# A change to a kernel

A Trainium2 kernel in Tile for eight cores. Each change is traced through the code before it is run; then its result is given, and at the end why.

## The inputs

From the reference program:

~~~python
D_MODEL = 1024
BATCH = 1
SEQ = 1024
DEPTH = 1
HEAD_DIM = 64
ATTN_WIDTH = D_MODEL // 2
N_ATTN_HEADS = ATTN_WIDTH // HEAD_DIM
N_KV_HEADS = 2
GQA_GROUP = N_ATTN_HEADS // N_KV_HEADS
KV_WIDTH = N_KV_HEADS * HEAD_DIM
N_BRANCH = 3
MLP_WIDTH = D_MODEL - ATTN_WIDTH
MLP_GROUP_DIM = 64
N_MLP_GROUPS = MLP_WIDTH // MLP_GROUP_DIM
MIX_WIDTH = ATTN_WIDTH + MLP_WIDTH
IN_SIZES = (ATTN_WIDTH, KV_WIDTH, KV_WIDTH, KV_WIDTH, KV_WIDTH, KV_WIDTH, KV_WIDTH,
            N_BRANCH * N_ATTN_HEADS, MLP_WIDTH, MLP_WIDTH)
IN_WIDTH = sum(IN_SIZES)
CMP_LEN = 32
CMP_STRIDE = 16
CMP_HIDDEN = 256
SLC_LEN = 64
SLC_TOPK = 16
WINDOW = 512
QBLK = 64
CHUNK = 128
D_FF = -(-8 * D_MODEL // (3 * 256)) * 256
ALPHA = (2.0 * DEPTH) ** 0.25
BETA = (8.0 * DEPTH) ** -0.25
LN_EPS = 1e-5
NEG = -1e30
FORCED_SCORE = 1e6
kernel_name = "hymba_nsa_gmlp_deepnorm_adaln"
_first_inputs = setup_float32
_narrow_inputs = setup_float32
~~~

The reference program's inputs, by name, type and shape, before any split over the cores:

~~~text
x: bfloat16 [1, 1024, 1024]
c: bfloat16 [1, 1024]
w_ada: bfloat16 [1, 1024, 6144]
b_ada: bfloat16 [1, 6144]
w_in: bfloat16 [1, 1024, 2328]
cmp_pos: bfloat16 [1, 2, 32, 64]
cmp_w1: bfloat16 [1, 2, 2048, 256]
cmp_w2: bfloat16 [1, 2, 256, 64]
vn_g: bfloat16 [1, 512]
vn_b: bfloat16 [1, 512]
w_s: bfloat16 [1, 8, 128, 128]
b_s: bfloat16 [1, 8, 128]
out_g: bfloat16 [1, 1024]
w_o: bfloat16 [1, 1024, 1024]
ln1_g: bfloat16 [1, 1024]
ln1_b: bfloat16 [1, 1024]
w1: bfloat16 [1, 1024, 2816]
w3: bfloat16 [1, 1024, 2816]
w2: bfloat16 [1, 2816, 1024]
ln2_g: bfloat16 [1, 1024]
ln2_b: bfloat16 [1, 1024]
~~~

## The kernel

This version passes the check below.

~~~python
from contextlib import ExitStack
import numpy as np
import ml_dtypes
import concourse.bass as bass
from concourse import libnrt, mybir
G = [list(range(8))]
BF = mybir.dt.bfloat16
F32 = mybir.dt.float32
ACT = mybir.ActivationFunctionType
ALU = mybir.AluOpType
AX = mybir.AxisListType
ALPHA = 2.0 ** 0.25
EPS = 1e-5
NEG = -1e30
P = 128
FF = 2816
NF = 22
NA = 3
def input_shard_spec():
    m = ("core_a", "core_b", "hbm")
    return {
        "x": (None, m, None),
        "c": (None, m),
        "w_ada": (None, m, None),
        "vn_g": (None, m),
        "vn_b": (None, m),
        "w_s": (None, m, None, None),
        "b_s": (None, m, None),
    }
def _aug_tables():
    pos = np.arange(1024)
    q = np.zeros((8, 4, 1024), np.float32)
    for r in range(8):
        q[r, 2:4] = 2.0 ** -(r + 1)
    k = np.zeros((2, 4, 1024), np.float32)
    k[0, 0] = 1
    k[1, 1] = 1
    k[:, 2] = (pos // 8) * 8
    k[:, 3] = pos % 8
    ce = 16 * np.arange(64) + 31
    c = np.zeros((33, 64), np.float32)
    c[2] = (ce // 8) * 8
    c[3] = ce % 8
    c[32] = 1
    return [t.astype(ml_dtypes.bfloat16) for t in (q, k, c)]
def gather_plan(parity, chip):
    phys = [libnrt.logical_to_physical_core_id(8 * chip + r, parity, trn_type="TRN2") for r in range(8)]
    root = libnrt.PhysicalAddress.from_phys(phys[0])
    return [(root, libnrt.get_dma_mask_from_physical(p, phys[0])) for p in phys]
def kernel(tc, ins, outs):
    nc = tc.nc
    out = outs[0]
    V, S, PE, GP, SP = nc.vector, nc.scalar, nc.tensor, nc.gpsimd, nc.sync
    qtab, ktab, ctab = _aug_tables()
    qtab_d = nc.inline_tensor(qtab, name="qtab")
    ktab_d = nc.inline_tensor(ktab, name="ktab")
    ctab_d = nc.inline_tensor(ctab, name="ctab")
    w_in = ins["w_in"][0].rearrange("(k p) f -> p k f", p=P)
    w1v = ins["w1"][0].rearrange("(k p) f -> p k f", p=P)
    w3v = ins["w3"][0].rearrange("(k p) f -> p k f", p=P)
    w2v = ins["w2"][0].rearrange("(k p) f -> p k f", p=P)
    es = ExitStack()
    with es:
        keep = es.enter_context(tc.sbuf_pool(name="keep", bufs=1))
        psum = es.enter_context(tc.psum_pool(name="psum", bufs=1))
        def T(pool, shape, dt, name, **kw):
            return pool.tile(list(shape), dt, name=name, **kw)
        def big(shape=(P, 1024), dt=F32):
            return T(psum, shape, dt, "big", bufs=2)
        def sm(shape, dt=F32):
            return T(psum, shape, dt, "sm", bufs=4)
        def broadcast(pairs, pat, kind):
            with tc.collective(replica_groups=G, shared_outs=[o for o, _, _ in pairs], sems=len(pairs)) as cc:
                todo = []
                for (o, i, pt), sem in zip(pairs, cc.sems):
                    inc = cc.remote_dma_broadcast_einops(o, i, remote_sem=sem, **{kind: pt or pat})
                    todo.append((sem, inc, o))
                for sem, inc, o in todo:
                    cc.wait_inc(sem, inc, acquire=[o])
        w1 = T(keep, [P, 8, FF], BF, "w1")
        w3 = T(keep, [P, 8, FF], BF, "w3")
        wo = T(keep, [P, 8, 1024], BF, "wo")
        xTm = T(keep, [P, 8, P], BF, "xTm")
        ident = T(keep, [P, P], BF, "ident")
        yall = T(keep, [P, 8, P], BF, "yall")
        ln2gr = T(keep, [1, 1024], BF, "ln2gr")
        ln2br = T(keep, [P, 1024], BF, "ln2br")
        hA = T(keep, [P, 8], F32, "hA")
        hB = T(keep, [P, 8], F32, "hB")
        g1a = T(keep, [P, 8], F32, "g1a")
        g2a = T(keep, [P, 8], F32, "g2a")
        colT = T(keep, [P, 72], F32, "colT")
        mhalf = T(keep, [P, 8], F32, "mhalf")
        onesm = T(keep, [P, P], BF, "onesm")
        negm = T(keep, [P, 1], BF, "negm")
        ones1 = T(keep, [P, P], BF, "ones1")
        dumr = T(keep, [P, 1], F32, "dumr")
        epsa = T(keep, [P, 1], F32, "epsa")
        attn_stack = ExitStack()
        attn = attn_stack.enter_context(tc.sbuf_pool(name="attn", bufs=1, side="right"))
        early_stack = ExitStack()
        early = early_stack.enter_context(tc.sbuf_pool(name="early", bufs=1))
        xT = [T(early, [P, 8, 4, P], BF, f"xT{i}") for i in range(2)]
        xs = T(early, [P, 1024], BF, "xs")
        cdup = xs
        wA = T(early, [P, 8, 256], BF, "wA")
        wAs = T(early, [P, 8, 256], BF, "wAs")
        wB = T(early, [P, 8, 259], BF, "wB")
        wad1 = T(early, [P, 2048], BF, "wad1")
        wad2 = T(early, [P, 4096], BF, "wad2")
        ccol = T(early, [P, 1], BF, "ccol")
        cT = T(early, [P, 1], BF, "cT")
        cth = T(early, [P, 1], F32, "cth")
        rows = T(early, [48, P], BF, "rows")
        rows2 = T(early, [24, P], BF, "rows2")
        modA = T(early, [P, 16], F32, "modA")
        modB = T(early, [P, 32], F32, "modB")
        modgA = T(early, [P, 8, 16], F32, "modgA")
        modgB = T(early, [P, 8, 32], F32, "modgB")
        ms1 = T(early, [P, 16], F32, "ms1")
        ms2 = T(early, [P, 32], F32, "ms2")
        sc1 = T(early, [P, 8], F32, "sc1")
        sh1 = T(early, [P, 8], BF, "sh1")
        tsc = T(early, [P, 8], F32, "tsc")
        biasA = T(early, [P, 3], F32, "biasA")
        browB = T(early, [P, 259], BF, "browB")
        cw1 = T(early, [P, 16, P], BF, "cw1")
        cw2 = T(early, [P, 2, 2, 64], BF, "cw2")
        posr = T(early, [16, P], BF, "posr")
        posT = T(early, [P, 16], F32, "posT")
        hid = T(early, [P, 64], BF, "hid")
        hida = T(early, [P, 8, 64], BF, "hida")
        hsel = T(early, [P, 4, 64], BF, "hsel")
        wsn = T(early, [P, P], BF, "wsn")
        tri01 = T(early, [P, P], BF, "tri01")
        wsT = T(attn, [P, P], BF, "wsT")
        qT = T(attn, [P, 1024], BF, "qT")
        ksT = T(attn, [P, 1024], BF, "ksT")
        kwT = T(attn, [P, 1024], BF, "kwT")
        kcT = T(attn, [P, 64], BF, "kcT")
        VV = T(attn, [P, 8, 2, 65], BF, "VV")
        vc1 = T(attn, [64, 65], BF, "vc1")
        maskd = T(attn, [P, P], BF, "maskd")
        maskdT = T(attn, [P, P], BF, "maskdT")
        maskf = T(attn, [P, P], BF, "maskf")
        maskfT = T(attn, [P, P], BF, "maskfT")
        maskc = T(attn, [P, 8, 64], BF, "maskc")
        maskcT = T(attn, [64, 1024], BF, "maskcT")
        uvg = T(attn, [P, 8, 131], BF, "uvg")
        ge = T(attn, [P, 8, P], F32, "ge")
        gate = T(attn, [P, 8, 3], F32, "gate")
        nm = T(attn, [P, 8, 2], BF, "nm")
        mc = T(attn, [P, 8], BF, "mc")
        vn = T(attn, [P, 8, 64], BF, "vn")
        sq = T(attn, [P, 8, 64], F32, "sq")
        Ym = T(attn, [P, 8, 64], F32, "Ym")
        Yc = T(attn, [P, 8, 64], F32, "Yc")
        Yn = T(attn, [P, 8, P], BF, "Yn")
        yT = T(attn, [P, 8, P], BF, "yT")
        ptc = T(attn, [64, 1024], BF, "ptc")
        outg = T(attn, [P, 1], BF, "outg")
        outgf = T(attn, [P, 1], F32, "outgf")
        bsc = T(attn, [P, 1], BF, "bsc")
        vngr = T(attn, [P, 64], BF, "vngr")
        vnbr = T(attn, [P, 64], BF, "vnbr")
        bst = T(attn, [P, 8, 6], F32, "bst")
        bmv = T(attn, [P, 8, 2], F32, "bmv")
        brs = T(attn, [P, 8], F32, "brs")
        ss = T(attn, [P, 16], F32, "ss")
        dum = T(attn, [P, 1], F32, "dum")
        ET = mybir.EngineType
        es.enter_context(tc.manual_schedule(engines={ET.PE, ET.Activation, ET.DVE, ET.SP}))
        S.dma_start(out=ccol[:], in_=ins["c"][0:1].rearrange("o t -> t o"))
        SP.dma_start(out=xs[:], in_=ins["x"][0])
        SP.dma_start(out=wad1[:], in_=ins["w_ada"][0, :, 0:2048])
        SP.dma_start(out=rows[:], in_=ins["b_ada"][0].rearrange("(k p) -> k p", p=P))
        pid = SP.partition_id()
        pidv = V.partition_id()
        off_q = pid * 64
        kvh = pid // 4
        unit_c = (pid // 2) % 2
        half = pid % 2
        def sel(t, fill, pattern, cm, base=0, op=ALU.is_ge):
            GP.affine_select(out=t, in_=t, pattern=pattern, compare_op=op, fill=fill, base=base, channel_multiplier=cm)
        V.memset(ident[:], 1.0)
        sel(ident[:], 0.0, [[-1, P]], 1, op=ALU.is_equal)
        V.memset(dum[:], 0.0)
        S.activation(dum[:], dum[:], ACT.Gelu_apprx_tanh)
        def win(dst, off):
            SP.dma_start(out=dst, in_=w_in[:, :, bass.ds(off, dst.shape[-1])])
        win(wA[:, :, 128:192], 1024 + kvh * 64)
        win(wA[:, :, 192:256], 512 + unit_c * 128 + kvh * 64)
        win(wA[:, :, 0:64], off_q)
        win(wA[:, :, 64:128], 768 + kvh * 64)
        V.memset(mhalf[:], -0.5)
        V.memset(onesm[:], 1.0 / 1024)
        V.memset(negm[:], -1.0 / 1024)
        V.memset(ones1[:], 0.0)
        V.memset(ones1[0:1], 1.0)
        V.memset(browB[:], 0.0)
        V.memset(epsa[:], EPS / ALPHA ** 2)
        eps64 = T(keep, [P, 1], F32, "eps64")
        V.memset(eps64[:], 64 * EPS)
        V.memset(maskd[:], 0.0)
        V.memset(maskdT[:], 0.0)
        V.memset(maskf[:], 0.0)
        V.memset(maskfT[:], 0.0)
        V.memset(tri01[:], 1.0)
        V.memset(maskc[:], 0.0)
        V.memset(maskcT[:], 0.0)
        def flip(src, rows_, cols):
            pt = sm([cols, rows_], BF)
            PE.transpose(pt[:], src, ident[0:rows_, 0:rows_])
            return pt
        S.activation(cth[:], ccol[:], ACT.Tanh, scale=0.5)
        V.tensor_scalar(cth[:], cth[:], 0.5, 0.5, ALU.mult, ALU.add)
        V.tensor_tensor(cT[:], cth[:], ccol[:], ALU.mult)
        ptx = sm([P, 8, P], BF)
        for k in range(8):
            PE.transpose(ptx[:, k, :], xs[:, k * P:(k + 1) * P], ident[:])
        V.tensor_copy(xTm[:, 0:4], ptx[:, 0:4])
        V.tensor_copy(xTm[:, 4:8], ptx[:, 4:8])
        pm = sm([P, 16])
        for t in range(16):
            PE.matmul(pm[:, t:t + 1], lhsT=wad1[:, t * P:(t + 1) * P], rhs=cT[:], start=True, stop=True)
        V.tensor_copy(modA[:], pm[:])
        for t in (qT, ksT, kwT, kcT):
            V.memset(t[64:128], 0.0)
        broadcast([(modgA[:], modA[:], "R p j -> S p R j"), (xT[0][:], xTm[:, 0:4], None), (xT[1][:], xTm[:, 4:8], None)],
                  "R p k t -> S p R k t", "repeat")
        pc = flip(rows[:], 48, P)
        V.tensor_copy(colT[:, 0:48], pc[:])
        def warm(n):
            pw = sm([P, 512])
            for _ in range(n):
                PE.matmul(pw[:], lhsT=ident[:], rhs=xTm[:, 0:4, :], start=True, stop=True)
        warm(14)
        sel(maskd[:], NEG, [[-1, P]], 1)
        sel(maskf[:], NEG, [[1, P]], -1, base=-1)
        sel(maskdT[:], NEG, [[1, P]], -1)
        sel(maskfT[:], NEG, [[-1, P]], 1, base=-1)
        sel(tri01[:], 0.0, [[1, P]], -1)
        sel(maskc[:], NEG, [[128, 8], [-16, 64]], 1, base=-31)
        V.memset(maskc[:, :, 63:64], NEG)
        sel(maskcT[:], NEG, [[1, 1024]], -16, base=-31)
        sel(maskcT[:], NEG, [[0, 1024]], -1, base=62)
        posv = ins["cmp_pos"][0].rearrange("c (h l) d -> c h l d", h=2)
        cw1v = ins["cmp_w1"][0].rearrange("c (h l d) f -> c h d l f", h=2, d=64)
        for hh in range(2):
            SP.dma_start(out=posr[:, 64 * hh:64 * hh + 64], in_=posv[bass.ds(unit_c, 1), hh])
        SP.dma_start(out=qT[64:68, :], in_=qtab_d[bass.ds(pid, 1), :, :])
        for i, n in enumerate(("ln1_g", "ln1_b", "ln2_g")):
            SP.dma_start(out=rows2[8 * i:8 * i + 8], in_=ins[n][0].rearrange("(k p) -> k p", p=P))
        win(wB[:, :, 0:64], 896 + kvh * 64)
        win(wB[:, :, 64:128], 1152 + kvh * 64)
        win(wB[:, :, 128:192], 1304 + off_q)
        win(wB[:, :, 192:256], 1816 + off_q)
        win(wB[:, :, 256:259], 1280 + pid * 3)
        SP.dma_start(out=ksT[64:68, :], in_=ktab_d[0])
        SP.dma_start(out=kwT[64:68, :], in_=ktab_d[1])
        for hh in range(2):
            SP.dma_start(out=cw1[64 * hh:64 * hh + 64], in_=cw1v[bass.ds(unit_c, 1), hh, :, :, bass.ds(half * 128, 128)])
        SP.dma_start(out=cw2[:], in_=ins["cmp_w2"][0].rearrange("c (h p) d -> p c h d", p=P))
        SP.dma_start(out=kcT[64:97, :], in_=ctab_d[:])
        SP.dma_start(out=wsn[:], in_=ins["w_s"][0, 0])
        SP.dma_start(out=bsc[:], in_=ins["b_s"][0].rearrange("o t -> t o"))
        SP.dma_start(out=vngr[:], in_=ins["vn_g"][0:1].broadcast_to([P, 64]))
        SP.dma_start(out=vnbr[:], in_=ins["vn_b"][0:1].broadcast_to([P, 64]))
        for hh in range(2):
            SP.dma_start(out=outg[64 * hh:64 * hh + 64], in_=ins["out_g"][0:1, bass.ds(512 * hh + off_q, 64)].rearrange("o t -> t o"))
        bulk = []
        def bulk_load(o, i, after=None):
            d = SP.dma_start(out=o, in_=i)
            dep = mybir.DependencyInfo(mybir.DependencyClass.Sync, mybir.DependencyReason.DATA)
            if len(bulk) >= 2:
                tc.add_manual_dep(d.ins, bulk[-2].ins.name, dep, reason="pace")
            if after is not None:
                tc.add_manual_dep(d.ins, after.ins.name, dep, reason="gate")
            bulk.append(d)
        bulk_load(wad2[:], ins["w_ada"][0, :, 2048:6144])
        wov = ins["w_o"][0].rearrange("(h s p) f -> h p s f", h=2, p=64)
        for hh in range(2):
            bulk_load(wo[64 * hh:64 * hh + 64], wov[hh])
        bulk_load(ln2gr[:], ins["ln2_g"][:])
        bulk_load(ln2br[:], ins["ln2_b"][0:1].broadcast_to([P, 1024]))
        GATE = 7
        for i in range(GATE):
            o = i * 256
            bulk_load(w1[:, :, o:o + 256], w1v[:, :, o:o + 256])
            bulk_load(w3[:, :, o:o + 256], w3v[:, :, o:o + 256])
        V.memset(VV[:, :, :, 64:65], 1.0)
        V.memset(vc1[:, 64:65], 1.0)
        V.tensor_reduce(ms1[:], modgA[:].rearrange("p r t -> p t r"), AX.X, ALU.add)
        V.scalar_tensor_tensor(sc1[:], ms1[:, 8:16], 1.0, colT[:, 8:16], ALU.add, ALU.add)
        V.tensor_tensor(sh1[:], ms1[:, 0:8], colT[:, 0:8], ALU.add)
        for k in range(8):
            if k % 4 == 3:
                S.activation(wAs[:, k, :], wA[:, k, :], ACT.Copy, scale=sc1[:, k:k + 1])
            else:
                V.tensor_scalar(wAs[:, k, :], wA[:, k, :], sc1[:, k:k + 1], None, ALU.mult)
        pb = sm([P, 3])
        for k in range(8):
            PE.matmul(pb[:, 0:1], lhsT=wA[:, k, 0:128], rhs=sh1[:, k:k + 1], start=(k == 0), stop=(k == 7))
        for k in range(8):
            PE.matmul(pb[:, 1:2], lhsT=wA[:, k, 128:256], rhs=sh1[:, k:k + 1], start=(k == 0), stop=(k == 7))
        for k in range(8):
            PE.matmul(pb[0:64, 2:3], lhsT=wA[:, k, 192:256], rhs=sh1[:, k:k + 1], start=(k == 0), stop=(k == 7))
        V.tensor_copy(biasA[:, 0:2], pb[:, 0:2])
        V.tensor_copy(biasA[0:64, 2:3], pb[0:64, 2:3])
        V.tensor_copy(biasA[64:128, 2:3], pb[64:128, 1:2])
        accs = {(0, 1): sm([P, 512]), (0, 0): sm([P, 512]), (1, 1): big((P, 2, 512))[:, 0, :], (1, 0): big((P, 2, 512))[:, 0, :]}
        def projA(kh, tt, hh):
            for k4 in range(4):
                k = kh * 4 + k4
                PE.matmul(accs[tt, hh][:, :], lhsT=wAs[:, k, tt * 128:tt * 128 + 128], rhs=xT[kh][:, 4 * hh:4 * hh + 4, k4, :],
                          start=(k == 0), stop=(k == 7))
        for tt in (0, 1):
            for hh in (1, 0):
                projA(0, tt, hh)
        for hh in (1, 0):
            projA(1, 0, hh)
        pp = flip(posr[:], 16, P)
        V.tensor_scalar(posT[:], pp[:], biasA[:, 2:3], None, ALU.add)
        pbb = sm([1, 259])
        for k in range(8):
            PE.matmul(pbb[:], lhsT=sh1[:, k:k + 1], rhs=wB[:, k, :], start=(k == 0), stop=(k == 7))
        for hh in (1, 0):
            projA(1, 1, hh)
        for hh in (1, 0):
            pa = accs[0, hh]
            cs = slice(hh * 512, hh * 512 + 512)
            V.tensor_scalar(qT[0:64, cs], pa[0:64], biasA[0:64, 0:1], 0.125, ALU.add, ALU.mult)
            S.activation(ksT[0:64, cs], pa[64:128], ACT.Identity, bias=biasA[64:128, 0:1])
        S.copy(browB[0:1], pbb[:])
        for k in range(8):
            V.tensor_scalar(wB[:, k, :], wB[:, k, :], sc1[:, k:k + 1], None, ALU.mult)
        V.memset(cdup[64:128, 1008:1024], 0.0)
        for hh in (1, 0):
            pa = accs[1, hh]
            cs = slice(hh * 512, hh * 512 + 512)
            S.activation(kwT[0:64, cs], pa[0:64], ACT.Identity, bias=biasA[0:64, 1:2])
            V.tensor_tensor(cdup[0:64, cs].rearrange("p (m l) -> p m l", l=16), pa[64:128].rearrange("p (m l) -> p m l", l=16),
                            posT[0:64].unsqueeze(1).to_broadcast([64, 32, 16]), ALU.add)
            lo = 0 if hh else 16
            n = 512 - lo
            V.tensor_tensor(cdup[64:128, hh * 512 + lo - 16:hh * 512 + 496].rearrange("p (m l) -> p m l", l=16),
                            pa[64:128, lo:512].rearrange("p (m l) -> p m l", l=16),
                            posT[64:128].unsqueeze(1).to_broadcast([64, n // 16, 16]), ALU.add)
        def proj_uv(j):
            pb = sm([P, 2, 131])
            for t in range(2):
                i = 2 * j + t
                PE.matmul(pb[:, t, :], lhsT=ones1[:], rhs=browB[:, 128:259], start=True, stop=False)
                for k in range(8):
                    PE.matmul(pb[:, t, :], lhsT=xT[k // 4][:, i, k % 4, :], rhs=wB[:, k, 128:259], start=False, stop=(k == 7))
            S.copy(uvg[:, 2 * j:2 * j + 2, :], pb[:])
        def proj_val(j, half):
            if half == 0:
                pvs[j] = sm([P, 4, 2, 64])
            pb = pvs[j]
            for t in (2 * half, 2 * half + 1):
                i = 4 * j + t
                PE.matmul(pb[:, t], lhsT=ones1[:], rhs=browB[:, 0:128], start=True, stop=False)
                for k in range(8):
                    PE.matmul(pb[:, t], lhsT=xT[k // 4][:, i, k % 4, :], rhs=wB[:, k, 0:128], start=False, stop=(k == 7))
            if half == 1:
                S.copy(VV[:, 4 * j:4 * j + 4, :, 0:64], pb[:])
        pvs = {}
        def branches(i):
            return ((ksT, 0), (kwT, max(0, i - 4)))
        def maxima(i, b):
            qs = slice(i * P, (i + 1) * P)
            ps = big((P, 2, 512))
            flat = ps[:].rearrange("p a b -> p (a b)")
            for bb in ((0, 1) if i < 4 else (b,)):
                kT, lo = branches(i)[bb]
                n = i + 1 - lo
                dst = ps[:, bb, :] if i < 4 else flat
                def blk(c0, c1, mk):
                    PE.matmul(dst[:, c0 * P:c1 * P], lhsT=qT[0:96, qs], rhs=kT[0:96, (lo + c0) * P:(lo + c1) * P], start=True, stop=mk is None)
                    if mk is not None:
                        PE.matmul(dst[:, c0 * P:c1 * P], lhsT=ident[:], rhs=mk[:], start=False, stop=True)
                c = 0
                if bb == 1 and i >= 4:
                    blk(0, 1, maskf)
                    c = 1
                while c < n - 1:
                    c1 = min(n - 1, (c // 4 + 1) * 4)
                    blk(c, c1, None)
                    c = c1
                blk(n - 1, n, maskd)
            if i >= 4:
                V.tensor_reduce(nm[:, i, b:b + 1], flat[:, 0:n * P], AX.X, ALU.max, negate=True)
            else:
                V.tensor_reduce(nm[:, i, :], ps[:, :, 0:(i + 1) * P], AX.X, ALU.max, negate=True)
        def max_rows(h):
            pmt = sm([P, 512])
            for kk in range(4):
                PE.matmul(pmt[64:66, kk * P:(kk + 1) * P], lhsT=nm[:, 4 * h + kk, :], rhs=ident[:], start=True, stop=True)
            S.copy(qT[64:66, h * 512:h * 512 + 512], pmt[64:66, :])
        V.tensor_scalar(outgf[:], outg[:], 8.0, None, ALU.mult)
        def gelu_half(h):
            t4 = slice(4 * h, 4 * h + 4)
            S.activation(ge[:, t4], uvg[:, t4, 0:128], ACT.Gelu_apprx_tanh)
            S.activation(gate[:, t4], uvg[:, t4, 128:131], ACT.Tanh, scale=0.5)
        def norm_stats():
            V.tensor_scalar(gate[:], gate[:], 0.5, 0.5, ALU.mult, ALU.add)
            for h in (1, 0):
                t4 = slice(4 * h, 4 * h + 4)
                for i in range(4 * h, 4 * h + 4):
                    V.bn_stats(bst[:, i, :], ge[:, i, 64:128])
                for i in range(4 * h, 4 * h + 4):
                    V.bn_aggr(bmv[:, i, :], bst[:, i, :])
                V.tensor_scalar(brs[:, t4], bmv[:, t4, 1], EPS, None, ALU.add)
                GP.tensor_tensor(brs[:, t4], brs[:, t4], mhalf[:, 0:4], ALU.pow)
        def norm_apply(h):
            t4 = slice(4 * h, 4 * h + 4)
            for i in range(4 * h, 4 * h + 4):
                V.tensor_scalar(vn[:, i, :], ge[:, i, 64:128], bmv[:, i, 0:1], brs[:, i:i + 1], ALU.subtract, ALU.mult)
            V.tensor_tensor(vn[:, t4], vn[:, t4], vngr[:].unsqueeze(1).to_broadcast([P, 4, 64]), ALU.mult)
            V.tensor_tensor(vn[:, t4], vn[:, t4], vnbr[:].unsqueeze(1).to_broadcast([P, 4, 64]), ALU.add)
        def compressed_keys():
            pk = sm([64, 2, 64])
            for hf in range(2):
                PE.matmul(pk[:, 0, :], lhsT=cw2[:, 0, hf, :], rhs=hsel[:, hf, :], start=(hf == 0), stop=(hf == 1))
            for hf in range(2):
                PE.matmul(pk[:, 1, :], lhsT=hsel[:, 2 + hf, :], rhs=cw2[:, 1, hf, :], start=(hf == 0), stop=(hf == 1))
            V.tensor_copy(kcT[0:64, :], pk[:, 0, :])
            V.tensor_copy(vc1[:, 0:64], pk[:, 1, :])
        def pick_hidden():
            V.tensor_copy(hsel[:], hida[:, bass.ds((pidv // 4) * 4, 4), :])
        def compressed_max():
            pcs = sm([P, 8, 64])
            for i in range(8):
                PE.matmul(pcs[:, i, :], lhsT=qT[:, i * P:(i + 1) * P], rhs=kcT[:], start=True, stop=False)
                PE.matmul(pcs[:, i, :], lhsT=ident[:], rhs=maskc[:, i, :], start=False, stop=True)
            V.tensor_reduce(mc[:], pcs[:], AX.X, ALU.max, negate=True)
        def compressed_rows():
            for hh in range(2):
                pmt = sm([P, 512])
                for kk in range(4):
                    i = hh * 4 + kk
                    PE.matmul(pmt[96:97, kk * P:(kk + 1) * P], lhsT=mc[:, i:i + 1], rhs=ident[:], start=True, stop=True)
                S.copy(qT[96:97, hh * 512:hh * 512 + 512], pmt[96:97, :])
        def compressed_scores():
            pst = big()
            for hh in range(2):
                cs = slice(hh * 512, hh * 512 + 512)
                PE.matmul(pst[0:64, cs], lhsT=kcT[:], rhs=qT[:, cs], start=True, stop=False)
                PE.matmul(pst[0:64, cs], lhsT=ident[0:64, 0:64], rhs=maskcT[:, cs], start=False, stop=True)
            S.activation(ptc[:], pst[0:64, :], ACT.Exp)
        coc = T(attn, [P, 8], F32, "coc")
        def compressed_values():
            sel(gate[:, 0, 0:1], 0.0, [[0, 1]], 1, base=-31)
            for hh in range(2):
                t4 = slice(hh * 4, hh * 4 + 4)
                poc = sm([P, 4, 65])
                for kk in range(4):
                    i = hh * 4 + kk
                    PE.matmul(poc[:, kk, :], lhsT=ptc[:, i * P:(i + 1) * P], rhs=vc1[:], start=True, stop=True)
                V.reciprocal(coc[:, t4], poc[:, :, 64])
                V.tensor_tensor(coc[:, t4], coc[:, t4], gate[:, t4, 0], ALU.mult)
                V.tensor_tensor(Yc[:, t4], poc[:, :, 0:64], coc[:, t4].unsqueeze(2).to_broadcast([P, 4, 64]), ALU.mult)
        def mod2_columns():
            V.tensor_reduce(ms2[:], modgB[:].rearrange("p r t -> p t r"), AX.X, ALU.add)
            V.tensor_tensor(ms2[:], ms2[:], colT[:, 16:48], ALU.add)
            V.tensor_scalar(g1a[:], ms2[:, 0:8], 1.0, 1.0 / ALPHA, ALU.add, ALU.mult)
            V.tensor_scalar(g2a[:], ms2[:, 24:32], 1.0, 1.0 / ALPHA, ALU.add, ALU.mult)
            V.tensor_scalar(tsc[:], ms2[:, 16:24], 1.0, None, ALU.add)
            V.tensor_tensor(hA[:], colT[:, 48:56], tsc[:], ALU.mult)
            V.tensor_tensor(hB[:], colT[:, 56:64], tsc[:], ALU.mult)
            V.tensor_tensor(hB[:], hB[:], ms2[:, 8:16], ALU.add)
        def scoresT(unit):
            i, bs = unit
            qs = slice(i * P, (i + 1) * P)
            ps = big((P, 2, 512) if len(bs) == 2 else (P, 1024))
            pt = T(attn, [P, 2, 512] if len(bs) == 2 else [P, 1024], BF, "pt", bufs=4)
            for b in bs:
                kT, lo = branches(i)[b]
                n = i + 1 - lo
                dst = ps[:, b, :] if len(bs) == 2 else ps
                for c in range(n):
                    mk = maskdT if c == n - 1 else (maskfT if b == 1 and i >= 4 and c == 0 else None)
                    sl = slice(c * P, (c + 1) * P)
                    PE.matmul(dst[:, sl], lhsT=kT[0:96, (lo + c) * P:(lo + c + 1) * P], rhs=qT[0:96, qs], start=True, stop=mk is None)
                    if mk is not None:
                        PE.matmul(dst[:, sl], lhsT=ident[:], rhs=mk[:], start=False, stop=True)
            if len(bs) == 2:
                S.activation(pt[:, :, 0:(i + 1) * P], ps[:, :, 0:(i + 1) * P], ACT.Exp)
            else:
                S.activation(pt[:, 0:n * P], ps[:, 0:n * P], ACT.Exp)
            return pt
        pos_ = {}
        def weigh(unit, pt):
            i, bs = unit
            if i // 2 not in pos_:
                pos_[i // 2] = sm([P, 2, 2, 65])
            po = pos_[i // 2]
            for b in bs:
                lo = branches(i)[b][1]
                n = i + 1 - lo
                src = pt[:, b, :] if len(bs) == 2 else pt
                for c in range(n):
                    PE.matmul(po[:, i % 2, b, :], lhsT=src[:, c * P:(c + 1) * P], rhs=VV[:, lo + c, b, :], start=(c == 0), stop=(c == n - 1))
        def mix(j, last=False):
            po = pos_[j]
            t2 = slice(2 * j, 2 * j + 2)
            co = T(attn, [P, 2, 2], F32, "co", bufs=2)
            V.reciprocal(co[:], po[:, :, :, 64])
            V.tensor_tensor(co[:], co[:], gate[:, t2, 1:3], ALU.mult)
            for b in range(2):
                for kk in range(2):
                    y = Yc[:, 2 * j + kk]
                    V.scalar_tensor_tensor(y, po[:, kk, b, 0:64], co[:, kk, b:b + 1], y, ALU.mult, ALU.add)
            pr = T(attn, [P, 2, 64], F32, "pr", bufs=2)
            if last:
                for kk in range(2):
                    S.activation(pr[:, kk], Yc[:, 2 * j + kk], ACT.Square, accum_out=ss[:, 2 * j + kk:2 * j + kk + 1])
                S.activation(ss[:, t2], ss[:, t2], ACT.Abs_reciprocal_sqrt, bias=eps64[:])
            else:
                V.tensor_tensor(pr[:], Yc[:, t2], Yc[:, t2], ALU.mult)
                V.tensor_reduce(ss[:, t2], pr[:], AX.X, ALU.add)
                V.tensor_scalar(ss[:, t2], ss[:, t2], 64 * EPS, None, ALU.add)
                GP.tensor_tensor(ss[:, t2], ss[:, t2], mhalf[:, 0:2], ALU.pow)
        def yn(j):
            t2 = slice(2 * j, 2 * j + 2)
            V.tensor_tensor(Yn[:, t2, 0:64], Yc[:, t2], ss[:, t2].unsqueeze(2).to_broadcast([P, 2, 64]), ALU.mult)
        def flip_y(j, *engs):
            py = sm([P, 2, P], BF)
            for kk in range(2):
                PE.transpose(py[:, kk, :], Yn[:, 2 * j + kk, :], ident[:])
            n = 2 // len(engs)
            for q, eng in enumerate(engs):
                dst, src = yT[:, 2 * j + q * n:2 * j + q * n + n], py[:, q * n:q * n + n]
                if eng is S:
                    S.activation(dst, src, ACT.Copy, scale=outgf[:])
                else:
                    V.tensor_scalar(dst, src, outgf[:], None, ALU.mult)
        def spatial():
            pg = sm([P, 8, 64])
            PE.matmul(pg[:], lhsT=wsT[:], rhs=vn[:], start=True, stop=True)
            V.scalar_tensor_tensor(Ym[:], pg[:], bsc[:], ge[:, :, 0:64], ALU.add, ALU.mult)
            GP.tensor_tensor(sq[:], Ym[:], Ym[:], ALU.mult)
        def spatial_norm():
            V.tensor_reduce(ss[:, 8:16], sq[:], AX.X, ALU.add)
            V.tensor_scalar(ss[:, 8:16], ss[:, 8:16], 64 * EPS, None, ALU.add)
            GP.tensor_tensor(ss[:, 8:16], ss[:, 8:16], mhalf[:], ALU.pow)
        def spatial_out():
            GP.tensor_tensor(Yn[:, :, 64:128], Ym[:], ss[:, 8:16].unsqueeze(2).to_broadcast([P, 8, 64]), ALU.mult)
        def compress_unit():
            ph = sm([P, 64])
            cv = cdup[:].rearrange("p (m l) -> p m l", l=16)
            for l in range(16):
                PE.matmul(ph[:], lhsT=cw1[:, l, :], rhs=cv[:, :, l], start=(l == 0), stop=(l == 15))
            S.activation(hid[:], ph[:], ACT.Gelu_apprx_tanh)
            broadcast([(hida[:], hid[:], None)], "R p n -> S p R n", "repeat")
        def second_modulation():
            pm2 = sm([P, 32])
            for t in range(32):
                PE.matmul(pm2[:, t:t + 1], lhsT=wad2[:, t * P:(t + 1) * P], rhs=cT[:], start=True, stop=True)
            V.tensor_copy(modB[:], pm2[:])
            broadcast([(modgB[:], modB[:], None)], "R p j -> S p R j", "repeat")
            pw = flip(wsn[:], P, P)
            V.tensor_tensor(wsT[:], pw[:], tri01[:], ALU.mult)
            pl = flip(rows2[:], 24, P)
            V.tensor_copy(colT[:, 48:72], pl[:])
        units = []
        for i in range(7, -1, -1):
            units += [(i, (0, 1))] if i < 4 else [(i, (0,)), (i, (1,))]
        pts = {}
        def U(u):
            pts[u] = scoresT(units[u])
        def W(u):
            weigh(units[u], pts.pop(u))
        proj_uv(3)
        maxima(7, 0)
        proj_uv(2)
        compress_unit()
        maxima(7, 1)
        maxima(6, 0)
        proj_uv(1)
        maxima(6, 1)
        maxima(5, 0)
        proj_uv(0)
        gelu_half(1)
        gelu_half(0)
        S.activation(dum[:], dum[:], ACT.Exp)
        maxima(5, 1)
        maxima(4, 0)
        pick_hidden()
        maxima(4, 1)
        proj_val(1, 0)
        second_modulation()
        max_rows(1)
        proj_val(1, 1)
        compressed_keys()
        U(0)
        compressed_max()
        norm_stats()
        proj_val(0, 0)
        U(1)
        maxima(3, 0)
        norm_apply(1)
        proj_val(0, 1)
        compressed_rows()
        U(2)
        W(0)
        norm_apply(0)
        compressed_scores()
        W(1)
        maxima(2, 0)
        U(3)
        spatial()
        W(2)
        compressed_values()
        maxima(1, 0)
        U(4)
        W(3)
        maxima(0, 0)
        spatial_norm()
        U(5)
        W(4)
        max_rows(0)
        mix(3)
        U(6)
        W(5)
        U(7)
        spatial_out()
        W(6)
        U(8)
        W(7)
        U(9)
        yn(3)
        W(8)
        mix(2)
        U(10)
        W(9)
        U(11)
        S.activation(dumr[:], epsa[:], ACT.Abs_reciprocal_sqrt)
        W(10)
        mix(1, True)
        flip_y(3, S)
        yn(2)
        W(11)
        mix(0, True)
        flip_y(2, S)
        yn(1)
        warm(2)
        flip_y(1, V)
        yn(0)
        warm(2)
        flip_y(0, V, S)
        warm(6)
        broadcast([(yall[:], yT[:], None)], "R p S t -> S p R t", "rearrange")
        early_stack.close()
        late = early_stack.enter_context(tc.sbuf_pool(name="late", bufs=1))
        w2 = T(late, [P, NF, 1024], BF, "w2")
        attn_stack.close()
        ffn = attn_stack.enter_context(tc.sbuf_pool(name="ffn", bufs=1, side="right"))
        zT = T(ffn, [P, 8, P], BF, "zT")
        zq = T(ffn, [P, 8, P], BF, "zq")
        zA = T(ffn, [P, 8, 130], BF, "zA")
        pms = big((P, 2, 512))
        pmean, pe2 = pms[:, 0, 0:P], pms[:, 1, 0:P]
        first = None
        mod2_columns()
        V.tensor_copy(zA[:, :, 128], hA[:])
        V.tensor_copy(zA[:, :, 129], hB[:])
        def stat1(o):
            PE.matmul(pmean, lhsT=onesm[:], rhs=zT[:, o, :], start=(o == 0), stop=(o == 7))
            PE.matmul(pe2, lhsT=onesm[:], rhs=zq[:, o, :], start=(o == 0), stop=(o == 7))
        for o in range(8):
            px = sm([P, P])
            for r in range(8):
                m = PE.matmul(px[:], lhsT=wo[:, r, o * P:(o + 1) * P], rhs=yall[:, r, :], start=(r == 0), stop=(r == 7))
                first = first or m
            V.scalar_tensor_tensor(zT[:, o, :], px[:], g1a[:, o:o + 1], xTm[:, o, :], ALU.mult, ALU.add)
            S.activation(zq[:, o, :], zT[:, o, :], ACT.Square)
            V.tensor_scalar(zA[:, o, 0:P], zT[:, o, :], hA[:, o:o + 1], None, ALU.mult)
            if o > 1:
                stat1(o - 2)
        stat1(6)
        pabs = [big((P, 2, 512))]
        def early(j, b, k):
            j0 = j % NA
            PE.matmul(pabs[-1][:, b, j0 * 130:j0 * 130 + 130], lhsT=(w1, w3)[b][:, k, j * P:(j + 1) * P], rhs=zA[:, k, :], start=(k == 0), stop=(k == 7))
        def early_rest(js):
            for j in js:
                for b in range(2):
                    for k in range(8):
                        early(j, b, k)
        for b in range(2):
            for k in range(7):
                early(0, b, k)
        stat1(7)
        for b in range(2):
            early(0, b, 7)
        early_rest(range(1, NA))
        for i in range(GATE, 11):
            o = i * 256
            bulk_load(w1[:, :, o:o + 256], w1v[:, :, o:o + 256], after=first if i == GATE else None)
            bulk_load(w3[:, :, o:o + 256], w3v[:, :, o:o + 256], after=first if i == GATE else None)
        for o in (0, 512, 256, 768):
            bulk_load(w2[:, :, o:o + 256], w2v[:, :, o:o + 256])
        var = T(ffn, [P, P], F32, "var")
        mb = T(ffn, [P, P], BF, "mb")
        rsb = T(ffn, [P, P], BF, "rsb")
        S.activation(var[:], pmean, ACT.Square)
        S.activation(mb[:], pmean, ACT.Copy, scale=-1.0)
        V.tensor_tensor(var[:], pe2, var[:], ALU.subtract)
        S.activation(rsb[:], var[:], ACT.Abs_reciprocal_sqrt, bias=epsa[:])
        zc = T(ffn, [P, 8, P], BF, "zc")
        h2 = T(ffn, [P, 8, P], BF, "h2")
        x1 = T(ffn, [P, 8, P], BF, "x1")
        V.tensor_tensor(zc[:], zT[:], mb[:].unsqueeze(1).to_broadcast([P, 8, P]), ALU.add)
        for hh in range(2):
            t4 = slice(4 * hh, 4 * hh + 4)
            V.tensor_tensor(zc[:, t4], zc[:, t4], rsb[:].unsqueeze(1).to_broadcast([P, 4, P]), ALU.mult)
            for k in range(4 * hh, 4 * hh + 4):
                if k % 4 == 3:
                    S.activation(h2[:, k, :], zc[:, k, :], ACT.Identity, scale=hA[:, k:k + 1], bias=hB[:, k:k + 1])
                else:
                    V.tensor_scalar(h2[:, k, :], zc[:, k, :], hA[:, k:k + 1], hB[:, k:k + 1], ALU.mult, ALU.add)
        gT = T(ffn, [P, NF, P], BF, "gT")
        pabs.append(big((P, 2, 512)))
        early_rest(range(NA, 2 * NA))
        for e in range(2):
            cor = T(ffn, [P, 2, NA, 2], F32, "cor", bufs=2)
            ta = T(ffn, [P, 2, NA, P], F32, "ta", bufs=2)
            sga = T(ffn, [P, NA, P], F32, "sga", bufs=2)
            pabv = pabs[e][:, :, 0:NA * 130].rearrange("p b (j n) -> p b j n", n=130)
            V.tensor_copy(cor[:], pabv[:, :, :, 128:130])
            for b in range(2):
                for j in range(NA):
                    V.scalar_tensor_tensor(ta[:, b, j], mb[:], cor[:, b, j, 0:1], pabv[:, b, j, 0:P], ALU.mult, ALU.add)
            for b in range(2):
                V.tensor_tensor(ta[:, b], ta[:, b], rsb[:].unsqueeze(1).to_broadcast([P, NA, P]), ALU.mult)
                for j in range(NA):
                    if b == 0:
                        S.activation(sga[:, j], ta[:, 0, j], ACT.Silu, bias=cor[:, 0, j, 1:2])
                    else:
                        V.scalar_tensor_tensor(gT[:, e * NA + j], ta[:, 1, j], cor[:, 1, j, 1:2], sga[:, j], ALU.add, ALU.mult)
        for f0 in range(2 * NA, NF, 4):
            n = min(4, NF - f0)
            pab = big((P, 2, 512))
            for j in range(n):
                for w_, b in ((w1, 0), (w3, 1)):
                    for k in range(8):
                        PE.matmul(pab[:, b, j * P:(j + 1) * P], lhsT=w_[:, k, (f0 + j) * P:(f0 + j + 1) * P], rhs=h2[:, k, :], start=(k == 0), stop=(k == 7))
            sg = T(ffn, [P, 512], F32, "sg", bufs=2)
            S.activation(sg[:, 0:n * P], pab[:, 0, 0:n * P], ACT.Silu)
            V.tensor_tensor(gT[:, f0:f0 + n, :].rearrange("p a b -> p (a b)"), sg[:, 0:n * P], pab[:, 1, 0:n * P], ALU.mult)
            if f0 == 2 * NA:
                for k in range(8):
                    GP.tensor_scalar(x1[:, k, :], zc[:, k, :], colT[:, 48 + k:49 + k], colT[:, 56 + k:57 + k], ALU.mult, ALU.add)
        S.activation(dumr[:], epsa[:], ACT.Abs_reciprocal_sqrt)
        z2 = T(ffn, [P, 8, P], BF, "z2")
        z2q = T(ffn, [P, 8, P], BF, "z2q")
        zg = T(ffn, [P, 8, P], BF, "zg")
        pst, po = big((P, 512)), big((P, 1024))
        pmc, pec = pst[:, 0:1], pst[:, 1:2]
        pmr = []
        order = [0, 4, 1, 5, 2, 6, 3, 7]
        pfs = {}
        def pf(o):
            if o not in pfs:
                pfs[o] = sm([P, P])
            return pfs[o][:]
        def ff2(o, f0, f1):
            for f in range(f0, f1):
                PE.matmul(pf(o), lhsT=w2[:, f, o * P:(o + 1) * P], rhs=gT[:, f, :], start=(f == 0), stop=(f == NF - 1))
        def post(o):
            V.scalar_tensor_tensor(z2[:, o, :], pf(o), g2a[:, o:o + 1], x1[:, o, :], ALU.mult, ALU.add)
            S.activation(z2q[:, o, :], z2[:, o, :], ACT.Square)
            V.tensor_scalar(zg[:, o, :], z2[:, o, :], colT[:, 64 + o:65 + o], None, ALU.mult)
        def stats(j, o):
            if not pmr:
                pmr.append(sm([1, P]))
            PE.matmul(pmr[0][:], lhsT=negm[:], rhs=z2[:, o, :], start=(j == 0), stop=(j == 7))
            PE.matmul(pmc, lhsT=z2[:, o, :], rhs=onesm[:, 0:1], start=(j == 0), stop=False)
            PE.matmul(pec, lhsT=z2q[:, o, :], rhs=onesm[:, 0:1], start=False, stop=(j == 7))
            PE.matmul(po[:, o * P:(o + 1) * P], lhsT=zg[:, o, :], rhs=ident[:], start=(o % 4 == 0), stop=False)
        ff2(0, 0, 18)
        ff2(4, 0, 18)
        ff2(0, 18, NF)
        post(0)
        ff2(4, 18, NF)
        post(4)
        for j in range(2, 8):
            o = order[j]
            ff2(o, 0, NF)
            post(o)
            stats(j - 2, order[j - 2])
        stats(6, order[6])
        stats(7, order[7])
        mrow = T(ffn, [1, P], BF, "mrow")
        mcol = T(ffn, [P, 1], F32, "mcol")
        e2 = T(ffn, [P, 1], F32, "e2")
        nvar = T(ffn, [P, 1], F32, "nvar")
        rcol = T(ffn, [P, 1], F32, "rcol")
        S.copy(mrow[:], pmr[0][:])
        V.tensor_copy(mcol[:], pmc)
        V.tensor_scalar(e2[:], pec, EPS / ALPHA ** 2, None, ALU.add)
        V.scalar_tensor_tensor(nvar[:], pmc, mcol[:], e2[:], ALU.mult, ALU.subtract)
        S.activation(rcol[:], nvar[:], ACT.Abs_reciprocal_sqrt)
        for hh in range(2):
            cs = slice(hh * 512, hh * 512 + 512)
            PE.matmul(po[:, cs], lhsT=mrow[:], rhs=ln2gr[0:1, cs], start=False, stop=True)
        ob = T(ffn, [P, 1024], BF, "ob")
        pieces = [slice(0, 256), slice(256, 640), slice(640, 1024)]
        oall = [w1[:, :, cs] for cs in pieces]
        near, far = slice(1, 4), slice(4, 8)
        for cs in pieces:
            V.scalar_tensor_tensor(ob[:, cs], po[:, cs], rcol[:], ln2br[:, cs], ALU.mult, ALU.add)
        dest = out[0].rearrange("(r p) f -> p r f", p=P)
        for cs in (slice(0, 256), slice(256, 1024)):
            SP.dma_start(out=out[0][0:P, cs], in_=ob[:, cs])
        with tc.collective(replica_groups=G, shared_outs=oall, sems=6, alternate_barrier_sems=True) as cc:
            for arm in tc.SwitchCoreId([mybir.EngineType.Pool], n=512):
                plan = gather_plan(arm.node_id_4 & 1, arm.logical // 8)
                rank = arm.logical % 8
                root, mask = plan[rank]
                if rank:
                    for h, cs in enumerate(pieces):
                        cc.remote_dma(oall[h][:, rank, :], ob[:, cs], remote_sem=cc.sems[2 * h + rank // 4],
                                      pid=root.pnc, routing_id=root.rid, dma_engine_mask=mask)
                else:
                    cc.wait_entry_barrier(synchronizes=oall)
                    for h in range(3):
                        for g, ranks in enumerate((near, far)):
                            cc.wait_inc(cc.sems[2 * h + g], sum(m.bit_count() for _, m in plan[ranks]), acquire=[oall[h][:, ranks, :]])
        for h, cs in enumerate(pieces):
            for ranks in ((slice(1, 8),) if h == 2 else (near, far)):
                SP.dma_start(out=dest[:, ranks, cs], in_=oall[h][:, ranks, :])
        attn_stack.close()
        early_stack.close()
~~~

## The check

Each version is built for the chip and then run in the instruction-level simulator with its race detector on. The run must end, and the outputs must be finite and agree with the reference within bounds. A version can fail by a data race, a semaphore race, a deadlock, NaN or inf, wrong values, a read of memory that it has not written, or a refusal by the build. The simulator fills memory that was never written with NaN and refuses most reads of bytes that still belong to an earlier tile. Tile gives a tile its slot at its first write; tiles of one tag take their slots in the order in which the code first writes them, while other ready work may be reordered; a deadlock over slots is found when the kernel is built.

## Change 1, to the kernel above

~~~diff
--- before.py
+++ after.py
@@ -370,7 +370,7 @@
             return ((ksT, 0), (kwT, max(0, i - 4)))
         def maxima(i, b):
             qs = slice(i * P, (i + 1) * P)
-            ps = big((P, 2, 512))
+            ps = sm((P, 2, 256)) if i < 2 else big((P, 2, 512))
             flat = ps[:].rearrange("p a b -> p (a b)")
             for bb in ((0, 1) if i < 4 else (b,)):
                 kT, lo = branches(i)[bb]
@@ -393,11 +393,10 @@
                 V.tensor_reduce(nm[:, i, b:b + 1], flat[:, 0:n * P], AX.X, ALU.max, negate=True)
             else:
                 V.tensor_reduce(nm[:, i, :], ps[:, :, 0:(i + 1) * P], AX.X, ALU.max, negate=True)
-        def max_rows(h):
-            pmt = sm([P, 512])
-            for kk in range(4):
-                PE.matmul(pmt[64:66, kk * P:(kk + 1) * P], lhsT=nm[:, 4 * h + kk, :], rhs=ident[:], start=True, stop=True)
-            S.copy(qT[64:66, h * 512:h * 512 + 512], pmt[64:66, :])
+        def max_row(i):
+            pmt = sm([P, P])
+            PE.matmul(pmt[64:66, :], lhsT=nm[:, i, :], rhs=ident[:], start=True, stop=True)
+            S.copy(qT[64:66, i * P:(i + 1) * P], pmt[64:66, :])
         V.tensor_scalar(outgf[:], outg[:], 8.0, None, ALU.mult)
         def gelu_half(h):
             t4 = slice(4 * h, 4 * h + 4)
@@ -416,9 +415,9 @@
         def norm_apply(h):
             t4 = slice(4 * h, 4 * h + 4)
             for i in range(4 * h, 4 * h + 4):
-                V.tensor_scalar(vn[:, i, :], ge[:, i, 64:128], bmv[:, i, 0:1], brs[:, i:i + 1], ALU.subtract, ALU.mult)
-            V.tensor_tensor(vn[:, t4], vn[:, t4], vngr[:].unsqueeze(1).to_broadcast([P, 4, 64]), ALU.mult)
-            V.tensor_tensor(vn[:, t4], vn[:, t4], vnbr[:].unsqueeze(1).to_broadcast([P, 4, 64]), ALU.add)
+                GP.tensor_scalar(vn[:, i, :], ge[:, i, 64:128], bmv[:, i, 0:1], brs[:, i:i + 1], ALU.subtract, ALU.mult)
+            GP.tensor_tensor(vn[:, t4], vn[:, t4], vngr[:].unsqueeze(1).to_broadcast([P, 4, 64]), ALU.mult)
+            GP.tensor_tensor(vn[:, t4], vn[:, t4], vnbr[:].unsqueeze(1).to_broadcast([P, 4, 64]), ALU.add)
         def compressed_keys():
             pk = sm([64, 2, 64])
             for hf in range(2):
@@ -473,7 +472,7 @@
         def scoresT(unit):
             i, bs = unit
             qs = slice(i * P, (i + 1) * P)
-            ps = big((P, 2, 512) if len(bs) == 2 else (P, 1024))
+            ps = sm((P, 2, 256)) if i < 2 else big((P, 2, 512) if len(bs) == 2 else (P, 1024))
             pt = T(attn, [P, 2, 512] if len(bs) == 2 else [P, 1024], BF, "pt", bufs=4)
             for b in bs:
                 kT, lo = branches(i)[b]
@@ -573,70 +572,76 @@
         def W(u):
             weigh(units[u], pts.pop(u))
         proj_uv(3)
+        proj_uv(2)
+        gelu_half(1)
+        proj_uv(1)
         maxima(7, 0)
-        proj_uv(2)
         compress_unit()
+        proj_uv(0)
+        gelu_half(0)
+        S.activation(dum[:], dum[:], ACT.Exp)
         maxima(7, 1)
         maxima(6, 0)
-        proj_uv(1)
+        max_row(7)
+        proj_val(1, 0)
+        U(0)
         maxima(6, 1)
+        norm_stats()
+        norm_apply(1)
+        norm_apply(0)
+        proj_val(1, 1)
+        U(1)
+        max_row(6)
         maxima(5, 0)
-        proj_uv(0)
-        gelu_half(1)
-        gelu_half(0)
-        S.activation(dum[:], dum[:], ACT.Exp)
+        proj_val(0, 0)
+        U(2)
         maxima(5, 1)
+        pick_hidden()
+        proj_val(0, 1)
+        compressed_keys()
+        U(3)
+        max_row(5)
+        compressed_max()
+        second_modulation()
         maxima(4, 0)
-        pick_hidden()
+        W(0)
+        U(4)
         maxima(4, 1)
-        proj_val(1, 0)
-        second_modulation()
-        max_rows(1)
-        proj_val(1, 1)
-        compressed_keys()
-        U(0)
-        compressed_max()
-        norm_stats()
-        proj_val(0, 0)
-        U(1)
+        W(1)
+        compressed_rows()
+        U(5)
+        max_row(4)
+        spatial()
+        compressed_scores()
+        W(2)
         maxima(3, 0)
-        norm_apply(1)
-        proj_val(0, 1)
-        compressed_rows()
-        U(2)
-        W(0)
-        norm_apply(0)
-        compressed_scores()
-        W(1)
+        W(3)
+        compressed_values()
+        U(6)
         maxima(2, 0)
-        U(3)
-        spatial()
-        W(2)
-        compressed_values()
+        mix(3)
+        max_row(3)
+        U(7)
         maxima(1, 0)
-        U(4)
-        W(3)
         maxima(0, 0)
+        W(4)
+        max_row(2)
         spatial_norm()
-        U(5)
-        W(4)
-        max_rows(0)
-        mix(3)
-        U(6)
         W(5)
-        U(7)
-        spatial_out()
+        U(8)
+        max_row(1)
+        max_row(0)
         W(6)
-        U(8)
+        U(9)
         W(7)
-        U(9)
+        U(10)
+        mix(2)
         yn(3)
-        W(8)
-        mix(2)
-        U(10)
-        W(9)
         U(11)
         S.activation(dumr[:], epsa[:], ACT.Abs_reciprocal_sqrt)
+        W(8)
+        spatial_out()
+        W(9)
         W(10)
         mix(1, True)
         flip_y(3, S)
~~~

### Trace

1. Hunks in order.
   - `maxima`: `ps` becomes `sm((P, 2, 256))` for i < 2 and stays `big` otherwise.
   - `max_rows(h)` becomes `max_row(i)`: an `sm([P, P])` tile, one matmul into `pmt[64:66, :]`, one ACT copy into 128 columns of `qT[64:66]`.
   - `norm_apply`: three kinds of operation move from `V` to `GP`, on `vn`, `ge`, `bmv`, `brs`, `vngr`, `vnbr`.
   - `scoresT`: `ps` becomes `sm((P, 2, 256))` for i < 2.
   - The driver sequence is reordered: `U` and `W` interleave with `maxima`, and `max_row` runs once per block.

2. Does the smaller score tile fit? Two halves of 256 fp32 make 2048 bytes, one PSUM bank, equal to an `sm` slot set by `[P, 512]` tiles. For i = 1, n = 2, so each branch fills columns 0:256, ending exactly at the half's end. For i = 0 each branch fills 0:128. The reduce reads `ps[:, :, 0:(i + 1) * P]`, and Exp reads the same range: only written columns. `flat` is a legal merge and is not used for i < 4. Units for i < 4 carry both branches, so `ps[:, b, :]` indexing holds.

3. Both branches now share one bank; can a start flag destroy a sum? The Trainium skill's PSUM page states that `first_mm` clears the written-bits of the whole bank on the quadrants it writes. In `maxima(1,0)` the order is columns 0:128 complete, 128:256 start then mask add, and likewise for branch 1 at 256. Each mask matmul with `start=False` follows its own start immediately. A later start clears bits, not data, of groups already finished. In `scoresT` with i = 1, c = 0 is whole and c = 1 is start plus mask, the same nesting. No open group is interrupted.

4. `max_row(i)`: `nm[:, i, :]` is [P, 2], so the output is 2 partitions at 64 and 128 columns. The copy covers `qT[64:66, i*P:(i+1)*P]`, reading partitions 64:66 of a fully written row range. All eight calls exist: 7, 6, 5, 4, 3, 2, 1, 0.

5. Is each `nm` complete before its `max_row`? Row 7 follows maxima (7,0) and (7,1). Row 6 follows (6,1), row 5 follows (5,1), row 4 follows (4,1). Rows 3, 2, 1, 0 follow their single calls. Each is closed by code order, from which Tile takes the dependency.

6. `maxima` multiplies `qT[0:96]`, whose rows 64 and 65 must be zero at that time, since `ktab` carries ones there. The initial values are the zero rows 0 and 1 of `qtab`. Columns of block i are overwritten only by `max_row(i)`, after both maxima of i. `max_row(7)` before `maxima(6, 1)` touches columns 896:1024, while that call reads 768:896. Values stay right.

7. Does `compressed_max` now see altered rows? It reads all rows of `qT` after `max_row(7)`, (6) and (5). Rows 0 and 1 of `ctab` are zero, so `kcT[64:66]` multiplies those finite entries by zero. Row 96 carries a one, but `qT[96]` is still zero from the memset, because `compressed_rows` comes later. `compressed_scores` follows `compressed_rows`. The result is unchanged.

8. `U` against rows: U(0) and U(1) use block 7, after `max_row(7)`. U(2) and U(3) use block 6, whose row precedes U(2). U(4) and U(5) follow `max_row(5)`; U(6) and U(7) follow `max_row(4)`; U(8) follows `max_row(3)`; U(9) follows `max_row(2)`; U(10) and U(11) follow rows 1 and 0. All shifted scores have their row.

9. `pt` has four slots. U(0) to U(3) fill them; W(0) precedes U(4), W(1) precedes U(5), W(2) and W(3) precede U(6) and U(7). Then 4, 5, 6, 7 are live; W(4) and W(5) come before U(8), W(6) before U(9), W(7) before U(10). At U(11) units 8, 9, 10 are live, making four. Never five.

10. `sm` has four slots. `pvs[1]` lives from `proj_val(1, 0)` to `proj_val(1, 1)`, with no other `sm` tile written between. `pvs[0]` likewise spans U(2), `maxima(5, 1)` and `pick_hidden`, none of them `sm`. `pos_[3]` lives W(0) to `mix(3)`; within it each other `sm` tile is consumed by its own function's ACT or DVE operation. `pos_[2]` lives W(4) to `mix(2)`, overlapping `max_row(2)`, (1), (0) and U(10), all consumed at once. `pos_[1]` starts at W(8), after `mix(2)`; `pos_[0]` joins at W(10). At most two accumulators plus short-lived tiles, and every releasing reader precedes the next need in program order, so no slot cycle appears. `big` tiles are each read by the same function that writes them.

11. `pos_[3]` holds four groups, one per (i, b), and W runs each group wholly before the next, so starts do not break sums.

12. GP operands in `norm_apply`: all are SBUF, so the PSUM ban on GpSimd is respected. Pointer scalars `bmv` and `brs` are fp32 [P, 1], a form that the `x1` statement also gives `GP.tensor_scalar`. Are they written? `norm_stats` fills `bst`, `bmv`, `brs` for both halves, including the GP power, just before. A Pool read of a preceding Pool output is ordered here by a tracked dependency, from which Tile adds the wait; the partitions also coincide, and the Trainium skill's GPSIMD page ties each Q7 core to its own 16. `vn` goes to `spatial` on PE by a tracked dependency.

13. `norm_stats` needs `ge` and `gate` for both halves: `gelu_half(1)` follows `proj_uv(3)` and `proj_uv(2)`, and `gelu_half(0)` follows (1) and (0). `second_modulation` writes `wsT` before `spatial`.

14. Can the Pool queue hang on a broadcast wait? `hid` depends on `cdup` and `cw1`, not on `vn`; `modB` depends on `wad2` and `cT`. Neither send needs a later Pool operation, and every core runs the same order. `pick_hidden` follows `compress_unit`, and `compressed_keys` follows it.

15. Tail: `VV` is complete by `proj_val(0, 1)`, before W(0). `compressed_values` writes `Yc` before `mix(3)`. `mix(2)` follows W(7), and `mix(1, True)` follows W(9). `spatial_out` comes before `flip_y(3, S)`, after `spatial_norm`. Each `Yn` half is written before its flip.

16. The riskiest new access is the early ACT write of `qT[64:66]` among remaining `maxima` calls; the per-block column slice `i * P:(i + 1) * P` closes it. Next is the four-deep `pt` use, closed by W(7) before U(11). No fault was met; the forecast is that the check passes.

Verdict before the run: it passes the check (chance of passing: 88 in 100).

### Result

The version passed the check.

## Why change 1 passed

A near version read memory that it had not written, or went out of bounds:

~~~text
concourse.bass_interp.WorkerFailure: Worker process crashed during simulation: 1 (exit code 1), 2 (exit code 1), 3 (exit code 1), 4 (exit code 1), 5 (exit code 1), 6 (exit code 1), 7 (exit code 1), 8 (exit code 1)
Worker 1 raised RuntimeError: Attempt to read data for sbuf tensor wsT_158 (id: 58) accessed memory that's uninitialized
(The other workers' errors are in this exception's `raised`, and on stderr.)
~~~

From that version to this one:

~~~diff
--- before.py
+++ after.py
@@ -603,4 +603,5 @@
         max_row(5)
         compressed_max()
+        second_modulation()
         maxima(4, 0)
         W(0)
@@ -621,5 +622,4 @@
         mix(3)
         max_row(3)
-        second_modulation()
         U(7)
         maxima(1, 0)
~~~

The reorder could most easily have broken at the one-time producers that the driver sequence moves past their readers. `second_modulation()` is the sole writer of `wsT`, through `V.tensor_tensor(wsT[:], pw[:], tri01[:], ALU.mult)`, and `spatial()` reads it as `lhsT=wsT[:]`. In this version `second_modulation()` stands after `compressed_max()`, ahead of `maxima(4, 0)`, so `spatial()` comes later in the code and Tile orders the matmul behind the write.

The near version has the call after `max_row(3)`, while `spatial()` stands further up, after `max_row(4)`. Its matmul then reads a tile that nothing has written, and the simulator reports uninitialized `wsT_158`. The two versions differ only in the place of that one call. The rule comes from the code together with the check's statement on unwritten memory: Tile derives a dependency from accesses already traced, so a read placed before its only write gets no edge to it.

The other risk is `qT[64:66]`, now written block by block. `max_row(i)` touches only the columns of block i, after every `maxima` call of that block, and before the first `U` of that block.

On a chip. No chip run of this version is shown, and a pass in the simulator leaves that open.

The trace in hindsight. The forecast was right. Step 13 holds the deciding check, "`second_modulation` writes `wsT` before `spatial`", though in one clause, while step 16 ranks the `qT` rows and `pt` slots as riskier. In step 10 the claim "with no other `sm` tile written between" holds: between `proj_val(1, 0)` and `proj_val(1, 1)` only `U(0)`, `maxima(6, 1)`, `norm_stats` and `norm_apply` run, and none of them writes an `sm` tile. The last sentence of step 10 is too wide: it holds for the `big` tiles of `maxima`, `scoresT` and `compressed_scores`, which the change moves, but `accs[1, hh]` is written by `projA` and read by the loop after it. The result settles, for the simulator, the doubts over slots and shared-bank groups in steps 3, 9 and 10.

To carry over. When a driver sequence is reordered, find for each tile with a single writer, such as `wsT`, the call that writes it and check that it stands before the first call that reads it.
